# A change to a kernel

A Trainium2 kernel in Tile for eight cores. Each change is traced through the code before it is run; then its result is given, and at the end why.

## The inputs

From the reference program:

~~~python
D_MODEL = 1024
BATCH = 1
SEQ = 1024
DEPTH = 2
N_META = 16
HEAD_DIM = 64
A_Q_HEADS = D_MODEL // HEAD_DIM
A_KV_HEADS = A_Q_HEADS // 4
IDX_HEADS = 8
IDX_DIM = 64
B_HEADS = D_MODEL // HEAD_DIM
D_FF = 4 * D_MODEL
BLOCK = 128
TOPK_MAX = 256
ROPE_THETA = 10000.0
EPS = 1e-6
N_A = DEPTH // 2
N_B = DEPTH - N_A
A_Q_W = A_Q_HEADS * HEAD_DIM
A_KV_W = A_KV_HEADS * HEAD_DIM
IDX_Q_W = IDX_HEADS * IDX_DIM
A_SPLITS = (A_Q_W, A_Q_W + A_KV_W, A_Q_W + 2 * A_KV_W,
            A_Q_W + 2 * A_KV_W + IDX_Q_W, A_Q_W + 2 * A_KV_W + IDX_Q_W + IDX_DIM)
A_IN_W = A_SPLITS[-1] + IDX_HEADS
B_W = B_HEADS * HEAD_DIM
KV_IN_W = 2 * B_W + B_HEADS
kernel_name = "yoco_dsa_fox_hybrid"
_drawn_inputs = setup_float32
def setup_float32(seed: int = 0) -> dict:
    key = jax.random.key(0)
    ks = jax.random.split(key, 18)
    def dense(k, shape, fan_in, scale=1.0):
        return jax.random.normal(k, shape, jnp.float32) * (scale * fan_in ** -0.5)
    def gain(k, shape):
        return 1.0 + 0.02 * jax.random.normal(k, shape, jnp.float32)
    kv_kv = dense(ks[11], (D_MODEL, 2 * B_W), D_MODEL)
    kv_f = dense(ks[17], (D_MODEL, B_HEADS), D_MODEL, 0.25)
    return {
        "x": jax.random.normal(ks[0], (BATCH, SEQ, D_MODEL), jnp.float32),
        "meta_tokens": jax.random.normal(ks[1], (N_META, D_MODEL), jnp.float32),
        "attn_norm": gain(ks[2], (DEPTH, D_MODEL)),
        "mlp_norm": gain(ks[3], (DEPTH, D_MODEL)),
        "mlp_w1": dense(ks[4], (DEPTH, D_MODEL, D_FF), D_MODEL),
        "mlp_w2": dense(ks[5], (DEPTH, D_FF, D_MODEL), D_FF),
        "a_w_in": dense(ks[6], (N_A, D_MODEL, A_IN_W), D_MODEL),
        "a_q_gain": gain(ks[7], (N_A, HEAD_DIM)),
        "a_k_gain": gain(ks[8], (N_A, HEAD_DIM)),
        "a_w_out": dense(ks[9], (N_A, A_Q_W, D_MODEL), A_Q_W),
        "kv_norm": gain(ks[10], (D_MODEL,)),
        "kv_w": jnp.concatenate([kv_kv, kv_f], axis=1),
        "kv_f_bias": jax.random.uniform(ks[12], (B_HEADS,), jnp.float32, 1.0, 4.0),
        "kv_k_gain": gain(ks[13], (HEAD_DIM,)),
        "b_w_q": dense(ks[14], (N_B, D_MODEL, B_W), D_MODEL),
        "b_q_gain": gain(ks[15], (N_B, HEAD_DIM)),
        "b_w_out": dense(ks[16], (N_B, B_W, D_MODEL), B_W),
    }
def setup_float32(seed=0):
    import zlib
    import numpy as np
    out = dict(_drawn_inputs(seed))
    spreads = {}
    factors = {'attn_norm': 3.578,
     'a_q_gain': 8.0,
     'a_k_gain': 8.0,
     'kv_norm': 8.0,
     'kv_k_gain': 8.0,
     'b_q_gain': 8.0}
    for name, (base, spread) in spreads.items():
        noise = np.random.default_rng([zlib.crc32(name.encode()), seed]).standard_normal(out[name].shape)
        drawn = base * np.exp(spread * noise) if base else spread * noise
        out[name] = __import__('jax').numpy.asarray(drawn.astype(out[name].dtype))
    for name, factor in factors.items():
        out[name] = (out[name] * factor).astype(out[name].dtype)
    return out
def setup_inputs():
    return {k: jnp.asarray(v).astype(jnp.bfloat16) for k, v in setup_float32(0).items()}
~~~

## The kernel

This version passes the check below. Parts that the changes do not touch are left out, as marked.

~~~python
from contextlib import ExitStack
import numpy as np
from concourse import mybir
import concourse.bass as bass
F16 = mybir.dt.float16
BF = mybir.dt.bfloat16
F32 = mybir.dt.float32
ALU = mybir.AluOpType
ACT = mybir.ActivationFunctionType
AX = mybir.AxisListType
G8 = [list(range(8))]
DBG = None
# ... lines 13 to 17 left out
def _tables():
    T = 1040
# ... lines 20 to 36 left out
    perm = np.zeros((128, 128), np.float32)
    for m in range(128):
        if m % 64 < 32:
            perm[m + 32, m] = -1.0
        else:
# ... lines 42 to 48 stand in the diff
    V, S, PL, PE = nc.vector, nc.scalar, nc.gpsimd, nc.tensor
    pid = nc.partition_id()
    cs_np, rw_np, mats_np = _tables()
    cs_d = nc.inline_tensor(cs_np)
    rw_d = nc.inline_tensor(rw_np)
    eye_d = nc.inline_tensor(np.eye(128, dtype=np.float32))
    mats_d = nc.inline_tensor(mats_np)
    x, meta = ins["x"], ins["meta_tokens"]
    win = ins["a_w_in"]
    out = outs[0]
    pers = tc.sbuf_pool(name="pers", bufs=1)
    wp_ = tc.sbuf_pool(name="wpool", bufs=11)
    with ExitStack() as ctx:
        pp = ctx.enter_context(pers)
        wp = ctx.enter_context(wp_)
        wchain = []
        wpools = {"a": wp}
        def dep(i, j, why):
            tc.add_manual_dep(i.ins, j.ins.name, mybir.DependencyInfo(mybir.DependencyClass.Sync, mybir.DependencyReason.DATA), reason=why)
        def wload(dst, src, after=None):
            i = nc.sync.dma_start(out=dst, in_=src)
            if len(wchain) >= 2:
                dep(i, wchain[-2], "pace")
            if after is not None:
                dep(i, after, "gate")
            wchain.append(i)
# ... lines 75 to 80 stand in the diff
        eyet = pp.tile([128, 128], F32, name="eyet")
        eye = eyet[:]
# ... lines 83 to 85 left out
        xm = pp.tile([2, 1024], BF, name="xm")
        nc.scalar.dma_start(out=xm[:], in_=meta[bass.ds(pid * 2, 2), :])
        wkiwi = pp.tile([128, 8, 72], BF, name="wkiwi")
        wI = wtile()
        wIv = wI[:].rearrange("p (c n) -> p c n", c=8)
# ... lines 91 to 109 stand in the diff
        kvr = ins["kv_w"].rearrange("(c p) n -> p c n", p=128)
        wf = pp.tile([128, 8, 16], BF, name="wf")
# ... lines 112 to 117 left out
        def load_w2(l, b, pool="a", after=None):
            t = wtile(pool)
            v = t[:].rearrange("p (f n) -> p f n", f=4)
            wload(v, ins["mlp_w2"][l].rearrange("(f p) n -> p f n", p=128)[:, 4 * b : 4 * b + 4, :], after)
            return v
        eyeb = pp.tile([128, 128], BF, name="eyeb")
# ... lines 124 to 137 left out
        gA = pp.tile([128, 16], F32, name="gA")
        gB = pp.tile([128, 28], F32, name="gB")
# ... lines 140 to 146 stand in the diff
        with tc.sbuf_pool(name="L0", bufs=1) as p0:
            oT = p0.tile([128, 8, 130], F16, name="oT")
            kT = p0.tile([128, 4, 1040], F16, name="kT")
            vaug = p0.tile([128, 9, 4, 128], F16, name="vaug")
            qhi = p0.tile([128, 16, 130], F16, name="qhi")
            q2 = p0.tile([68, 16, 130], F16, name="q2")
# ... lines 153 to 159 stand in the diff
                    wps = ps.tile([128, 512], F32, name="wps", tag="sm")
                    for _ in range(10):
                        PE.matmul(wps[:], lhsT=onesb[:, 0:128], rhs=onesb[:], start=True, stop=True)
                    s2 = pi.tile([128, 2], F32, name="s2")
                    V.memset(s2[:], 1.0)
# ... lines 165 to 171 stand in the diff
                    xps = ps.tile([128, 8, 128], BF, name="xps", tag="sm")
                    for c in range(8):
# ... lines 174 to 203 left out
                    def proj(dst, w, col0, ncol, n):
                        for c in range(8):
                            for hl in range(2):
                                PE.matmul(dst, lhsT=w[:, c, col0 : col0 + ncol], rhs=xhl[:, hl, c, 0:n], start=c == 0 and hl == 0, stop=c == 7 and hl == 1)
# ... lines 208 to 213 left out
                    kia = pi.tile([64, 130], F32, name="kia")
                    V.tensor_tensor(kia[:], ki32[:], cst[0:64, 0, :], ALU.mult)
# ... lines 216 to 247 stand in the diff
                            PE.matmul(wips[:], lhsT=xhl[:, hl, c, 0:128], rhs=wkiwi[:, c, 64:72], start=c == 0 and hl == 0, stop=c == 7 and hl == 1)
                    aw = pi.tile([128, 8], F32, name="aw")
# ... lines 250 to 280 stand in the diff
                    w1 = [load_w1(0, b) for b in range(8)]
                    w2 = [load_w2(0, 0)]
                    gps2 = ps.tile([128, 28], BF, name="gps2", tag="sm")
                    PE.transpose(gps2[:], grow[:], eyeb[0:28, 0:28])
                    S.copy(gB[:], gps2[:])
# ... lines 286 to 319 stand in the diff
                        V.tensor_tensor(kcat[64:128, e::2, :], kr[64 * e : 64 * e + 64, :, :], kcat[0:64, e::2, :], ALU.subtract)
                    inc = cc.remote_dma_broadcast_einops(kall[:], kcat[:].rearrange("p g t -> p (g t)"), remote_sem=cc.sems[1], repeat="R p f -> S p R f")
                    cc.wait_inc(cc.sems[1], inc, acquire=[kall[:]])
                    vs = pi.tile([128, 256], F16, name="vs")
                    vms = pi.tile([2, 256], F16, name="vms")
                    for (dst, a, b, n, col) in ((vs, 0, 128, 128, 0), (vms, 128, 130, 2, 1)):
# ... lines 326 to 329 left out
                        S.activation(dst[:], vp[0:n, :], ACT.Copy, scale=vr[0:n, 1, col : col + 1])
                    inc = cc.remote_dma_broadcast_einops(vall[:], vs[:], remote_sem=cc.sems[2], repeat="R (k i) f -> S (R i) k f", sizes=dict(k=8, i=16))
# ... lines 332 to 337 stand in the diff
                V.tensor_reduce(lo[:], acc, AX.X, ALU.min)
                sc = pi.tile([128, 1048], F32, name="sc")
# ... lines 340 to 379 left out
                v8 = pi.tile([128, 8], F32, name="v8")
                V.max(v8[:], sc[:, 0:1040])
# ... lines 382 to 398 stand in the diff
                PL.tensor_copy(vaug[0:16, 0, :, 0:64], vmall[:].rearrange("p (g d) -> p g d", g=4))
                S.copy(eyeh[:], eye)
                S.activation(neyeb[:], eye, ACT.Copy, scale=-1.0)
                S.copy(blkb[:], blk)
                S.copy(fb[:], fbb[:])
            wp2 = ctx.enter_context(tc.sbuf_pool(name="wpool2", bufs=4, side="right"))
            wpools["b"] = wp2
            w2 += [load_w2(0, b, "b") for b in range(1, 5)]
            with tc.sbuf_pool(name="L0a", bufs=2) as pa, tc.psum_pool(name="psB", bufs=2) as ps:
                k2 = pa.tile([68, 4, 1040], F16, name="k2", bufs=1)
                V.memset(k2[64:68, :, :], 64.0)
                for g in range(4):
                    S.copy(k2[0:64, g, :], kT[0:64, g, :])
                eye4 = pa.tile([128, 4, 128], BF, name="eye4", bufs=1)
                V.tensor_copy(eye4[:], eyeb[:].unsqueeze(1).to_broadcast([128, 4, 128]))
# ... lines 414 to 420 stand in the diff
                    V.tensor_tensor(mt[:], msp[:], B[:, 0:16].unsqueeze(1).to_broadcast([128, 4, 16]), ALU.add)
# ... lines 422 to 451 stand in the diff
                    S.activation(rl4[:], pv[64:128, :, :], ACT.Ln)
                    S.activation(rl4[:], rl4[:], ACT.Exp, scale=-1.0)
                    for e in range(2):
                        V.tensor_tensor(oT[64 * e : 64 * e + 64, 2 * g : 2 * g + 2, 0:128], pv[0:64, e::2, :], rl4[:, e::2, :], ALU.mult)
                def meta_queries():
                    mm = pa.tile([8, 16], F32, name="mm")
                    V.tensor_scalar(mm[:], iot[0:8, 0:16], rwt[0:8, 3:4], NEG, ALU.is_gt, ALU.mult)
                    qmh = pa.tile([128, 32], F16, name="qmh")
# ... lines 460 to 466 stand in the diff
                    sm = pa.tile([8, 4, 16], F32, name="sm")
                    V.tensor_tensor(sm[:], psm[:], mm[:].unsqueeze(1).to_broadcast([8, 4, 16]), ALU.add)
# ... lines 469 to 471 left out
                    S.activation(sm[:], sm[:], ACT.Exp)
                    V.tensor_reduce(mxm[:], sm[:], AX.X, ALU.add)
# ... lines 474 to 485 stand in the diff
                        V.tensor_copy(oT[64 * e : 64 * e + 64, :, 128:130].rearrange("p (g b) t -> p g b t", g=4), pvm[:, :, e::2, :])
                max_pass(0)
# ... lines 488 to 494 left out
                attend(3)
# ... lines 496 to 502 stand in the diff
                    V.tensor_tensor(hT[:, a : a + 2, :], op[:], xT[:, a : a + 2, :], ALU.add)
# ... lines 504 to 545 left out
        with tc.sbuf_pool(name="M0", bufs=1) as pm, tc.psum_pool(name="psC", bufs=4) as ps:
# ... lines 547 to 555 left out
        with tc.sbuf_pool(name="L1", bufs=1) as p1:
# ... lines 557 to 561 left out
            kt = p1.tile([128, 1040], F16, name="kt1")
            qt = p1.tile([128, 1024], F16, name="qt1")
# ... lines 564 to 575 stand in the diff
                    uk = pa.tile([128, 8, 130], F16, name="uk")
# ... lines 577 to 603 left out
                    ab = pa.tile([16, 130], F32, name="ab")
                    S.activation(ab[:], fp[:], ACT.Abs, bias=fb[:])
                    S.activation(ab[:], ab[:], ACT.Exp, scale=-1.0)
                    S.activation(ab[:], ab[:], ACT.Ln, bias=1.0)
# ... lines 608 to 613 stand in the diff
                    cc.wait_inc(cc.sems[0], inc, acquire=[kall[:]])
                    qsend = pa.tile([128, 8, 128], F16, name="qsend")
                    qkproj(wQ1, uq, 128, g8q[:], qsend)
                    inc = cc.remote_dma_broadcast_einops(qall[:], qsend[:], remote_sem=cc.sems[1], rearrange="R p S f -> S p R f")
                    cc.wait_inc(cc.sems[1], inc, acquire=[qall[:]])
# ... lines 619 to 625 left out
                    inc = cc.remote_dma_broadcast_einops(vall[:], vsend[:], remote_sem=cc.sems[2], rearrange="R p S f -> S p R f")
                    cc.wait_inc(cc.sems[2], inc, acquire=[vall[:]])
                    def order(dst, src, meta=True):
                        if meta:
                            i_ = V.tensor_copy(dst[:, 16:1040].rearrange("p (k R i) -> p k R i", k=8, R=8), src[:, :, 0:128].rearrange("p R (k i) -> p k R i", k=8))
# ... lines 631 to 634 left out
                    lft = pa.tile([16, 1040], F32, name="lft")
# ... lines 636 to 653 stand in the diff
                    g_v = order(vt[:], vall[:])
# ... lines 655 to 667 left out
                with tc.sbuf_pool(name="L1b", bufs=2) as pa, tc.psum_pool(name="psE", bufs=2) as ps:
                    osend = pa.tile([128, 8, 128], F16, name="osend", bufs=1)
                    hs = [slice(0, 64), slice(64, 128)]
# ... lines 671 to 698 stand in the diff
                    for hf in range(2):
                        pv = [ps.tile([128, 512], F32, name="pv%d" % e, tag="pv") for e in range(2)]
                        last = 4 * hf + 4
                        for ch in range(last + 1):
                            nk = 16 if ch == 0 else 128
# ... lines 704 to 710 stand in the diff
                                dgv = dgs[2 * hf + e][:].rearrange("p k q -> p (k q)")
# ... lines 712 to 714 left out
                            for e in range(2):
                                pt = pa.tile([128, 512], BF, name="pt1", bufs=4)
# ... lines 717 to 724 left out
                    inc = cc.remote_dma_broadcast_einops(oall[:], osend[:], remote_sem=cc.sems[4], rearrange="R p S f -> S p R f")
                    cc.wait_inc(cc.sems[4], inc, acquire=[oall[:]])
# ... lines 727 to 737 left out
        with tc.sbuf_pool(name="M1", bufs=1) as pm, tc.psum_pool(name="psG", bufs=3) as ps:
# ... lines 739 to 741 left out
            with tc.collective(replica_groups=G8, shared_outs=[yall[:]], sems=len(pieces)) as cc:
                zT = mlp_up(pm, ps, 1, 128, w1b)
                ov = out[0].rearrange("(k r i) d -> k i r d", k=8, r=8)
                for pi_, (a, b) in enumerate(pieces):
# ... lines 746 to 752 left out
                    inc = cc.remote_dma_broadcast_einops(yv[pi_], ys[:, 0 : b - a], remote_sem=cc.sems[pi_], repeat="R p f -> S p R f")
                    cc.wait_inc(cc.sems[pi_], inc, acquire=[yv[pi_]])
                    for k in range(8):
                        (nc.sync if k % 2 else nc.scalar).dma_start(out=ov[k, :, :, a:b], in_=yv[pi_][16 * k : 16 * k + 16])
~~~

## The check

Each version is built for the chip and then run in the instruction-level simulator with its race detector on. The run must end, and the outputs must be finite and agree with the reference within bounds. A version can fail by a data race, a semaphore race, a deadlock, NaN or inf, wrong values, a read of memory that it has not written, or a refusal by the build. The simulator fills memory that was never written with NaN and refuses most reads of bytes that still belong to an earlier tile. Tile gives a tile its slot at its first write; tiles of one tag take their slots in the order in which the code first writes them, while other ready work may be reordered; a deadlock over slots is found when the kernel is built.

## Change 1, to the kernel above

~~~diff
--- before.py
+++ after.py
@@ -42,7 +42,7 @@
             perm[m - 32, m] = 1.0
     blk = np.kron(np.eye(2), np.ones((64, 64))).astype(np.float32) / 64.0
     maskT = np.where(p[:, None] > p[None, :], NEG, 0.0).astype(np.float32)
-    mats = np.stack([perm, blk, perm, maskT, maskT.T], axis=1)
+    mats = np.stack([perm, blk, maskT, maskT.T], axis=1)
     return cs, rw, np.ascontiguousarray(mats)
 def kernel(tc, ins, outs):
     nc = tc.nc
@@ -75,6 +75,7 @@
             return i
         def wtile(pool="a"):
             return wpools[pool].tile([128, 4096], BF, name="w", tag="w")
+        S.preload_act_table_set("natural_log_exp_and_others")
         xn = pp.tile([128, 1024], BF, name="xn")
         xv = x.rearrange("b (k r i) d -> b k r i d", k=8, r=8, i=16)
         nc.sync.dma_start(out=xn[:], in_=xv[0, :, bass.ds(pid, 1), :, :])
@@ -91,19 +92,19 @@
         wrows = win[0].rearrange("(c p) n -> p c n", p=128)
         nc.sync.dma_start(out=wkiwi[:], in_=wrows[:, :, 2048:2120])
         cst = pp.tile([128, 2, 130], F32, name="cst")
+        mats = pp.tile([128, 4, 128], F32, name="mats")
+        nc.scalar.dma_start(out=mats[:, 0:2, :], in_=mats_d[:, 0:2, :])
         nc.scalar.dma_start(out=cst[:], in_=cs_d[bass.ds(pid, 1), :, :, :])
-        mats = pp.tile([128, 5, 128], F32, name="mats")
-        nc.scalar.dma_start(out=mats[:, 0:2, :], in_=mats_d[:, 0:2, :])
         perm, blk = mats[:, 0, :], mats[:, 1, :]
         for hh in range(2):
             nc.sync.dma_start(out=wIv[:, :, 256 * hh : 256 * hh + 256], in_=wrows[:, :, 1536 + 256 * hh : 1792 + 256 * hh])
         rwt = pp.tile([128, 6], F32, name="rwt")
-        nc.scalar.dma_start(out=rwt[:], in_=rw_d[bass.ds(pid, 1), :, :])
+        nc.gpsimd.dma_start(out=rwt[:], in_=rw_d[bass.ds(pid, 1), :, :])
         grow = pp.tile([28, 128], BF, name="grow")
         for i, ap in enumerate((ins["a_q_gain"][0:1, :], ins["a_k_gain"][0:1, :], ins["b_q_gain"][0:1, :], ins["kv_k_gain"].rearrange("(o d) -> o d", o=1))):
-            nc.scalar.dma_start(out=grow[24 + i : 25 + i, :].rearrange("o (e d) -> o e d", e=2), in_=ap.unsqueeze(1).to_broadcast([1, 2, 64]))
-        nc.scalar.dma_start(out=grow[0:16, :], in_=ins["mlp_norm"].rearrange("l (c p) -> (l c) p", p=128))
-        nc.scalar.dma_start(out=grow[16:24, :], in_=ins["kv_norm"].rearrange("(c p) -> c p", p=128))
+            nc.gpsimd.dma_start(out=grow[24 + i : 25 + i, :].rearrange("o (e d) -> o e d", e=2), in_=ap.unsqueeze(1).to_broadcast([1, 2, 64]))
+        nc.gpsimd.dma_start(out=grow[0:16, :], in_=ins["mlp_norm"].rearrange("l (c p) -> (l c) p", p=128))
+        nc.gpsimd.dma_start(out=grow[16:24, :], in_=ins["kv_norm"].rearrange("(c p) -> c p", p=128))
         wKV = wtile()
         wKVv = wKV[:].rearrange("p (c n) -> p c n", c=8)
         wload(wKVv, wrows[:, :, 1024:1536])
@@ -140,7 +141,6 @@
         hT = pp.tile([128, 8, 130], F32, name="hT")
         xT = pp.tile([128, 8, 130], BF, name="xT")
         iot = pp.tile([128, 1040], F32, name="iot")
-        S.preload_act_table_set("natural_log_exp_and_others")
         def rsqrt_act(dst, src, n, scale=1.0, bias=None):
             S.activation(dst, src, ACT.Ln, scale=scale, bias=epst[:n, :] if bias is None else bias)
             S.activation(dst, dst, ACT.Exp, scale=-0.5)
@@ -153,7 +153,7 @@
             B = p0.tile([128, 1040], BF, name="B")
             vmall = p0.tile([16, 256], F16, name="vmall")
             with tc.sbuf_pool(name="L0i", bufs=1) as pi, tc.psum_pool(name="psA", bufs=2) as ps:
-                kiall = pi.tile([128, 8, 130], F16, name="kiall")
+                kiall = pi.tile([128, 8, 260], F16, name="kiall")
                 kall = pi.tile([128, 8, 520], F16, name="kall")
                 vall = pi.tile([128, 8, 256], F16, name="vall")
                 with tc.collective(replica_groups=G8, shared_outs=[kiall[:], kall[:], vall[:], vmall[:]], sems=4) as cc:
@@ -165,7 +165,7 @@
                     jk = pi.tile([128, 1040], BF, name="jk", tag="jk", bufs=2)
                     S.activation(jk[:, 0:1024], xn[:], ACT.Square, accum_out=s2[:, 0:1])
                     jk2 = pi.tile([128, 1040], BF, name="jk2", tag="jk", bufs=2)
-                    S.activation(jk2[0:2, 0:1024], xm[:], ACT.Square, accum_out=s2[0:2, 1:2])
+                    V.scalar_tensor_tensor(jk2[0:2, 0:1024], xm[:], 1.0, xm[:], ALU.mult, ALU.mult, accum_out=s2[0:2, 1:2])
                     gps = ps.tile([128, 16], BF, name="gps", tag="sm")
                     PE.transpose(gps[:], growA[:], eyeb[0:16, 0:16])
                     V.tensor_copy(gA[:], gps[:])
@@ -216,32 +216,13 @@
                     kib = pi.tile([64, 130], F32, name="kib")
                     V.tensor_tensor(kib[:], kirot[:], cst[0:64, 1, :], ALU.mult)
                     V.tensor_tensor(kia[:], kia[:], kib[:], ALU.add)
-                    kicat = pi.tile([128, 130], F16, name="kicat")
-                    V.tensor_copy(kicat[0:64, :], kia[:])
-                    V.tensor_tensor(kicat[64:128, :], kia[:], kicat[0:64, :], ALU.subtract)
-                    inc = cc.remote_dma_broadcast_einops(kiall[:], kicat[:], remote_sem=cc.sems[0], repeat="R p f -> S p R f")
+                    kicat = pi.tile([128, 2, 130], F16, name="kicat")
+                    V.tensor_copy(kicat[0:64, 0, :], kia[:])
+                    S.copy(kicat[64:128, 0, :], kia[:])
+                    V.tensor_tensor(kicat[0:64, 1, :], kia[:], kicat[0:64, 0, :], ALU.subtract)
+                    g_ki = V.tensor_copy(kicat[64:128, 1, :], kicat[0:64, 1, :])
+                    inc = cc.remote_dma_broadcast_einops(kiall[:], kicat[:].rearrange("p a f -> p (a f)"), remote_sem=cc.sems[0], repeat="R p f -> S p R f")
                     cc.wait_inc(cc.sems[0], inc, acquire=[kiall[:]])
-                    qips = ps.tile([128, 4, 128], F32, name="qips", tag="sm")
-                    for j in range(4):
-                        proj(qips[:, j, :], wIv, 128 * j, 128, 128)
-                    qi32 = pi.tile([128, 4, 128], F32, name="qi32")
-                    S.copy(qi32[:], qips[:])
-                    qirot = ps.tile([128, 4, 128], F32, name="qirot", tag="sm")
-                    PE.matmul(qirot[:], lhsT=perm, rhs=qi32[:], start=True, stop=True)
-                    cosb = cst[:, 0:1, 0:128].to_broadcast([128, 4, 128])
-                    sinb = cst[:, 1:2, 0:128].to_broadcast([128, 4, 128])
-                    qib = pi.tile([128, 4, 128], F32, name="qib", tag="t4", bufs=4)
-                    V.tensor_tensor(qi32[:], qi32[:], cosb, ALU.mult)
-                    V.tensor_tensor(qib[:], qirot[:], sinb, ALU.mult)
-                    V.tensor_tensor(qi32[:], qi32[:], qib[:], ALU.add)
-                    qidh = pi.tile([128, 8, 128], F16, name="qidh")
-                    qidl = pi.tile([128, 8, 128], F16, name="qidl")
-                    for e in range(2):
-                        s_ = qi32[64 * e : 64 * e + 64, :, :]
-                        S.copy(qidh[0:64, e::2, :], s_)
-                        S.copy(qidh[64:128, e::2, :], s_)
-                        V.tensor_tensor(qidl[0:64, e::2, :], s_, qidh[64 * e : 64 * e + 64, e::2, :], ALU.subtract)
-                        V.tensor_copy(qidl[64:128, e::2, :], qidl[0:64, e::2, :])
                     wips = ps.tile([128, 8], F32, name="wips", tag="sm")
                     for c in range(8):
                         for hl in range(2):
@@ -250,31 +231,51 @@
                     S.activation(aw[:], wips[:], ACT.Abs)
                     sg = pi.tile([128, 8], F32, name="sg")
                     S.activation(sg[:], wips[:], ACT.Sign)
-                    def reorder(eng, dst, src, a, meta_too=True):
-                        i_ = eng.tensor_copy(dst[:, 16:1040].rearrange("p (k R i) -> p k R i", k=8, R=8), src[:, :, a : a + 128].rearrange("p R (k i) -> p k R i", k=8))
+                    qih = pi.tile([128, 4, 128], F16, name="qih")
+                    qil = pi.tile([128, 4, 128], F16, name="qil")
+                    for j in range(4):
+                        qips = ps.tile([128, 128], F32, name="qips", tag="sm")
+                        proj(qips[:], wIv, 128 * j, 128, 128)
+                        qi32 = pi.tile([128, 128], F32, name="qi32", bufs=2)
+                        S.copy(qi32[:], qips[:])
+                        qirot = ps.tile([128, 128], F32, name="qirot", tag="sm")
+                        PE.matmul(qirot[:], lhsT=perm, rhs=qi32[:], start=True, stop=True)
+                        qia = pi.tile([128, 128], F32, name="qia", bufs=2)
+                        V.tensor_tensor(qia[:], qi32[:], cst[:, 0, 0:128], ALU.mult)
+                        qib = pi.tile([128, 128], F32, name="qib", bufs=2)
+                        V.tensor_tensor(qib[:], qirot[:], cst[:, 1, 0:128], ALU.mult)
+                        V.tensor_tensor(qia[:], qia[:], qib[:], ALU.add)
+                        S.copy(qih[:, j, :], qia[:])
+                        V.tensor_tensor(qil[:, j, :], qia[:], qih[:, j, :], ALU.subtract)
+                    def reorder(eng, dst, src, a):
+                        eng.tensor_copy(dst[:, 16:1040].rearrange("p (k R i) -> p k R i", k=8, R=8), src[:, :, a : a + 128].rearrange("p R (k i) -> p k R i", k=8))
                         eng.tensor_copy(dst[:, 0:16].rearrange("p (R i) -> p R i", R=8), src[:, :, a + 128 : a + 130])
-                        return i_
-                    kiT = pi.tile([128, 1040], F16, name="kiT")
-                    g_ki = reorder(V, kiT, kiall, 0)
+                    kih = pi.tile([128, 1040], F16, name="kih")
+                    kil = pi.tile([128, 1040], F16, name="kil")
+                    reorder(V, kih, kiall, 0)
+                    reorder(V, kil, kiall, 130)
                     accw = pi.tile([128, 1048], F32, name="accw")
                     acc = accw[:, 0:1040]
-                    for h in range(8):
-                        lp = ps.tile([128, 1536], F32, name="lp", tag="big")
+                    for j in range(4):
+                        lp = [ps.tile([128, 1536], F32, name="lp%d" % e, tag="big") for e in range(2)]
                         for a, b in ((0, 512), (512, 1024), (1024, 1040)):
-                            PE.matmul(lp[:, a:b], lhsT=qidh[:, h, :], rhs=kiT[:, a:b], start=True, stop=False)
-                            PE.matmul(lp[:, a:b], lhsT=qidl[:, h, :], rhs=kiT[:, a:b], start=False, stop=True)
-                        rl = pi.tile([128, 1040], F32, name="rl", tag="t4", bufs=4)
-                        S.activation(rl[:], lp[:, 0:1040], ACT.Relu, scale=aw[:, h : h + 1])
-                        if h == 0:
-                            V.tensor_scalar(acc, rl[:], sg[:, 0:1], None, ALU.mult)
-                        else:
-                            V.scalar_tensor_tensor(acc, rl[:], sg[:, h : h + 1], acc, ALU.mult, ALU.add)
+                            for i_, (qq, kk) in enumerate(((qih, kih), (qih, kil), (qil, kih))):
+                                for e in range(2):
+                                    PE.matmul(lp[e][:, a:b], lhsT=qq[64 * e : 64 * e + 64, j, :], rhs=kk[64 * e : 64 * e + 64, a:b], start=i_ == 0, stop=i_ == 2)
+                        for e in range(2):
+                            h = 2 * j + e
+                            rl = pi.tile([128, 1040], F32, name="rl", tag="t4", bufs=4)
+                            S.activation(rl[:], lp[e][:, 0:1040], ACT.Relu, scale=aw[:, h : h + 1])
+                            if h == 0:
+                                V.tensor_scalar(acc, rl[:], sg[:, 0:1], None, ALU.mult)
+                            else:
+                                V.scalar_tensor_tensor(acc, rl[:], sg[:, h : h + 1], acc, ALU.mult, ALU.add)
                     wQ = [wtile(), wtile()]
                     for b in range(2):
                         wload(wQ[b][:].rearrange("p (c n) -> p c n", c=8), wrows[:, :, 512 * b : 512 * b + 512], g_ki)
                     wload(wf[:], kvr[:, :, 2048:2064])
                     wload(fbb[:], ins["kv_f_bias"].rearrange("(h o) -> h o", o=1))
-                    wload(mats[:, 2:5, :], mats_d[:, 2:5, :])
+                    wload(mats[:, 2:4, :], mats_d[:, 2:4, :])
                     wO = [wtile(), wtile()]
                     for b in range(2):
                         wload(wO[b][:].rearrange("p (c n) -> p c n", c=4), ins["a_w_out"][0].rearrange("(c p) n -> p c n", p=128)[:, 4 * b : 4 * b + 4, :])
@@ -286,34 +287,32 @@
                     PL.iota(iot[:], [[1, 1040]], base=0, channel_multiplier=0, allow_small_or_imprecise_dtypes=True)
                     PL.memset(vaug[:], 1.0)
                     PL.tensor_scalar(eyeeps[:], eye, EPS, 1.0, ALU.mult, ALU.mult)
-                    def qk(nch, n, w, gcol, gscale, tag):
-                        raw = pi.tile([128, 8, 130], F32, name="raw" + tag, tag="t4", bufs=4)
-                        sqt = pi.tile([128, 8, 130], F32, name="sqt" + tag, tag="t4", bufs=4)
-                        g = pi.tile([128, 1], F32, name="g" + tag)
-                        S.activation(g[:], gB[:, gcol : gcol + 1], ACT.Copy, scale=gscale)
+                    def qk(j0, nch, w, g, tag):
+                        raw = pi.tile([128, 4, 130], F32, name="raw" + tag, tag="raw", bufs=2)
+                        sqt = pi.tile([128, 4, 130], F32, name="sqt" + tag, tag="sqt", bufs=1)
+                        scl = pi.tile([128, 4, 130], F32, name="scl" + tag, tag="scl", bufs=2)
                         for a in range(0, nch, 2):
                             qps = ps.tile([128, 2, 130], F32, name="qps", tag="sm")
-                            for j in range(a, a + 2):
-                                proj(qps[:, j - a, :], w[j // 4], 128 * (j % 4), 128, 130)
+                            for j in range(j0 + a, j0 + a + 2):
+                                proj(qps[:, j - j0 - a, :], w[j // 4], 128 * (j % 4), 128, 130)
                             S.activation(sqt[:, a : a + 2, :], qps[:], ACT.Square)
-                            S.activation(raw[:, a : a + 2, :], qps[:], ACT.Copy, scale=g[:])
-                        scl = pi.tile([128, 8, 130], F32, name="scl" + tag, tag="t4", bufs=4)
-                        for a in range(0, nch, 2):
+                            S.activation(raw[:, a : a + 2, :], qps[:], ACT.Copy, scale=g)
                             st = ps.tile([128, 2, 130], F32, name="nst", tag="sm")
                             PE.matmul(st[:], lhsT=blk, rhs=sqt[:, a : a + 2, :], start=True, stop=False)
                             PE.matmul(st[:], lhsT=eyeeps[:], rhs=vbc.unsqueeze(1).to_broadcast([128, 2, 130]), start=False, stop=True)
                             S.activation(scl[:, a : a + 2, :], st[:], ACT.Ln)
-                        S.activation(scl[:, 0:nch, :], scl[:, 0:nch, :], ACT.Exp, scale=-0.5)
-                        PL.tensor_tensor(raw[:, 0:nch, :], raw[:, 0:nch, :], scl[:, 0:nch, :], ALU.mult)
-                        for a in range(0, nch, 2):
+                            S.activation(scl[:, a : a + 2, :], scl[:, a : a + 2, :], ACT.Exp, scale=-0.5)
+                            PL.tensor_tensor(raw[:, a : a + 2, :], raw[:, a : a + 2, :], scl[:, a : a + 2, :], ALU.mult)
                             rt = ps.tile([128, 2, 130], F32, name="nrt", tag="sm")
                             PE.matmul(rt[:], lhsT=perm, rhs=raw[:, a : a + 2, :], start=True, stop=True)
                             S.copy(scl[:, a : a + 2, :], rt[:])
-                        PL.tensor_tensor(raw[:, 0:nch, :], raw[:, 0:nch, :], cst[:, 0:1, :].to_broadcast([128, nch, 130]), ALU.mult)
-                        PL.tensor_tensor(scl[:, 0:nch, :], scl[:, 0:nch, :], cst[:, 1:2, :].to_broadcast([128, nch, 130]), ALU.mult)
-                        PL.tensor_tensor(raw[:, 0:nch, :], raw[:, 0:nch, :], scl[:, 0:nch, :], ALU.add)
+                            PL.tensor_tensor(raw[:, a : a + 2, :], raw[:, a : a + 2, :], cst[:, 0:1, :].to_broadcast([128, 2, 130]), ALU.mult)
+                            PL.tensor_tensor(scl[:, a : a + 2, :], scl[:, a : a + 2, :], cst[:, 1:2, :].to_broadcast([128, 2, 130]), ALU.mult)
+                            PL.tensor_tensor(raw[:, a : a + 2, :], raw[:, a : a + 2, :], scl[:, a : a + 2, :], ALU.add)
                         return raw[:, 0:nch, :]
-                    kr = qk(2, 130, [wKVv], 25, 1.0, "k")
+                    g8 = pi.tile([128, 1], F32, name="g8")
+                    S.activation(g8[:], gB[:, 24:25], ACT.Copy, scale=0.125)
+                    kr = qk(0, 2, [wKVv], gB[:, 25:26], "k")
                     kcat = pi.tile([128, 4, 130], F16, name="kcat")
                     for e in range(2):
                         PL.tensor_copy(kcat[0:64, e::2, :], kr[64 * e : 64 * e + 64, :, :])
@@ -332,6 +331,14 @@
                     cc.wait_inc(cc.sems[2], inc, acquire=[vall[:]])
                     inc = cc.remote_dma_broadcast_einops(vmall[:], vms[:], remote_sem=cc.sems[3], repeat="R p f -> S (R p) f")
                     cc.wait_inc(cc.sems[3], inc, acquire=[vmall[:]])
+                wQv = [w_[:].rearrange("p (c n) -> p c n", c=8) for w_ in wQ]
+                for j0 in (0, 4):
+                    qr = qk(j0, 4, wQv, g8[:], "q")
+                    for e in range(2):
+                        qs = slice(2 * j0 + e, 2 * j0 + 8, 2)
+                        S.copy(qhi[0:64, qs, :], qr[64 * e : 64 * e + 64, :, :])
+                        PL.tensor_copy(qhi[64:128, qs, :], qr[64 * e : 64 * e + 64, :, :])
+                        PL.tensor_tensor(q2[0:64, qs, :], qr[64 * e : 64 * e + 64, :, :], qhi[64 * e : 64 * e + 64, qs, :], ALU.subtract)
                 cb = pi.tile([128, 1040], BF, name="cb")
                 V.tensor_scalar(cb[:], iot[:], rwt[:, 0:1], -1e30, ALU.is_gt, ALU.mult)
                 lo = pi.tile([128, 1], F32, name="lo")
@@ -382,17 +389,12 @@
                 r8 = pi.tile([128, 1], F32, name="r8")
                 V.tensor_scalar(r8[:], chi[:], -1.0, 256.0, ALU.mult, ALU.add)
                 V.tensor_tensor(r8[:], r8[:], rwt[:, 1:2], ALU.min)
-                g8 = pi.tile([128, 8], F32, name="g8")
-                V.tensor_scalar(g8[:], iot[:, 0:8], r8[:], 6e30, ALU.is_ge, ALU.mult)
-                V.scalar_tensor_tensor(v8[:], g8[:], -3e30, v8[:], ALU.add, ALU.max)
+                g8v = pi.tile([128, 8], F32, name="g8v")
+                V.tensor_scalar(g8v[:], iot[:, 0:8], r8[:], 6e30, ALU.is_ge, ALU.mult)
+                V.scalar_tensor_tensor(v8[:], g8v[:], -3e30, v8[:], ALU.add, ALU.max)
                 s3 = accw
                 V.match_replace(s3[:], v8[:], sc[:], 9e30)
                 V.scalar_tensor_tensor(B[:], s3[:, 0:1040], 5e30, mw[:], ALU.is_lt, ALU.mult)
-                qr = qk(8, 130, [w_[:].rearrange("p (c n) -> p c n", c=8) for w_ in wQ], 24, 0.125, "q")
-                for e in range(2):
-                    S.copy(qhi[0:64, e::2, :], qr[64 * e : 64 * e + 64, :, :])
-                    PL.tensor_copy(qhi[64:128, e::2, :], qr[64 * e : 64 * e + 64, :, :])
-                    PL.tensor_tensor(q2[0:64, e::2, :], qr[64 * e : 64 * e + 64, :, :], qhi[64 * e : 64 * e + 64, e::2, :], ALU.subtract)
                 for g in range(4):
                     reorder(PL, kT[:, g, :], kall, 130 * g)
                 PL.tensor_copy(vaug[:, 1:9, :, 0:64], vall[:].rearrange("p k (g d) -> p k g d", g=4))
@@ -414,7 +416,7 @@
                 junk = pa.tile([128, 1024], BF, name="junk", bufs=1)
                 def max_pass(g):
                     m4 = pa.tile([128, 4], F32, name="m4")
-                    msp = ps.tile([128, 4, 16], F32, name="msp", tag="ms", bufs=1)
+                    msp = ps.tile([128, 4, 16], F32, name="msp", tag="st", bufs=6)
                     for hh in range(4):
                         PE.matmul(msp[:, hh, :], lhsT=qhi[:, 4 * g + hh, 0:128], rhs=kT[:, g, 0:16], start=True, stop=True)
                     mt = pa.tile([128, 4, 16], F32, name="mt")
@@ -422,30 +424,31 @@
                     mt2 = pa.tile([128, 4], F32, name="mt2")
                     V.tensor_reduce(mt2[:], mt[:], AX.X, ALU.max)
                     for hh in range(4):
-                        sp = ps.tile([128, 1024], F32, name="sp", tag="big")
                         for a in range(2):
-                            PE.matmul(sp[:, 512 * a : 512 * a + 512], lhsT=qhi[:, 4 * g + hh, 0:128], rhs=kT[:, g, 16 + 512 * a : 528 + 512 * a], start=True, stop=True)
-                        V.tensor_tensor_reduce(out=junk[:], in0=sp[:], in1=B[:, 16:1040], scale=1.0, scalar=-3e38, op0=ALU.add, op1=ALU.max, accum_out=m4[:, hh : hh + 1])
+                            sp = ps.tile([128, 512], F32, name="sp", tag="st", bufs=6)
+                            PE.matmul(sp[:], lhsT=qhi[:, 4 * g + hh, 0:128], rhs=kT[:, g, 16 + 512 * a : 528 + 512 * a], start=True, stop=True)
+                            prev = mt2 if a == 0 else m4
+                            V.tensor_tensor_reduce(out=junk[:, 0:512], in0=sp[:], in1=B[:, 16 + 512 * a : 528 + 512 * a], scale=1.0, scalar=prev[:, hh : hh + 1], op0=ALU.add, op1=ALU.max, accum_out=m4[:, hh : hh + 1])
                     mb = pa.tile([128, 4], BF, name="mb")
-                    V.tensor_tensor(mb[:], m4[:], mt2[:], ALU.max)
+                    V.tensor_copy(mb[:], m4[:])
                     mh = pa.tile([128, 4], F16, name="mh")
                     V.tensor_scalar(mh[:], mb[:], -1.0 / 64.0, None, ALU.mult)
-                    mtp = ps.tile([4, 128], F16, name="mtp", tag="ms", bufs=1)
+                    mtp = ps.tile([4, 128], F16, name="mtp", tag="st", bufs=6)
                     PE.transpose(mtp[:], mh[:], eyeh[:])
                     V.tensor_tensor(q2[64:68, 4 * g : 4 * g + 4, 0:128], mtp[:].unsqueeze(1).to_broadcast([4, 4, 128]), eyet[0:4, 0:4].unsqueeze(2).to_broadcast([4, 4, 128]), ALU.mult)
                 def attend(g):
-                    pv = ps.tile([128, 4, 128], F32, name="pv", tag="pv", bufs=1)
+                    pv = ps.tile([128, 4, 128], F32, name="pv", tag="pv", bufs=2)
                     for ch in range(9):
                         j = ch - 1
                         c0 = 0 if ch == 0 else 16 + 128 * j
                         nk = 16 if ch == 0 else 128
                         q0 = 0 if ch == 0 else 16 * j
-                        st = ps.tile([128, 4, 128], F32, name="st", tag="st")
+                        st = ps.tile([128, 4, 128], F32, name="st", tag="st", bufs=6)
                         sv = st[0:nk, :, q0:128]
                         PE.matmul(sv, lhsT=kT[:, g, c0 : c0 + nk], rhs=qhi[:, 4 * g : 4 * g + 4, q0:128], start=True, stop=False)
                         PE.matmul(sv, lhsT=B[:, c0 : c0 + nk], rhs=eye4[:, :, q0:128], start=False, stop=False)
                         PE.matmul(sv, lhsT=k2[:, g, c0 : c0 + nk], rhs=q2[:, 4 * g : 4 * g + 4, q0:128], start=False, stop=True)
-                        pt = pa.tile([128, 4, 128], BF, name="pt", bufs=3)
+                        pt = pa.tile([128, 4, 128], BF, name="pt", bufs=4)
                         S.activation(pt[0:nk, :, q0:128], sv, ACT.Exp)
                         PE.matmul(pv[:, :, q0:128], lhsT=vaug[0:nk, ch, g, :], rhs=pt[0:nk, :, q0:128], start=ch == 0, stop=ch == 8)
                     rl4 = pa.tile([64, 4, 128], F32, name="rl4")
@@ -460,7 +463,7 @@
                     V.tensor_copy(qmh[:].rearrange("p (h t) -> p h t", t=2), qhi[:, :, 128:130])
                     qml = pa.tile([64, 32], F16, name="qml")
                     V.tensor_copy(qml[:].rearrange("p (h t) -> p h t", t=2), q2[0:64, :, 128:130])
-                    psm = ps.tile([8, 4, 16], F32, name="psm", tag="st")
+                    psm = ps.tile([8, 4, 16], F32, name="psm", tag="st", bufs=6)
                     for g in range(4):
                         PE.matmul(psm[:, g, :], lhsT=qmh[:, 8 * g : 8 * g + 8], rhs=kT[:, g, 0:16], start=True, stop=False)
                         PE.matmul(psm[:, g, :], lhsT=qml[:, 8 * g : 8 * g + 8], rhs=kT[0:64, g, 0:16], start=False, stop=True)
@@ -474,12 +477,12 @@
                     V.reciprocal(mxm[:], mxm[:])
                     pmn = pa.tile([8, 4, 16], F16, name="pmn")
                     V.tensor_tensor(pmn[:], sm[:], mxm[:].unsqueeze(2).to_broadcast([8, 4, 16]), ALU.mult)
-                    pmt = ps.tile([16, 4, 8], F16, name="pmt", tag="st")
+                    pmt = ps.tile([16, 4, 8], F16, name="pmt", tag="st", bufs=6)
                     for g in range(4):
                         PE.transpose(pmt[:, g, :], pmn[:, g, :], eyeh[0:8, 0:8])
                     pmts = pa.tile([16, 4, 8], F16, name="pmts")
                     V.tensor_copy(pmts[:], pmt[:])
-                    pvm = ps.tile([64, 4, 4, 2], F32, name="pvm", tag="st")
+                    pvm = ps.tile([64, 4, 4, 2], F32, name="pvm", tag="st", bufs=6)
                     for g in range(4):
                         PE.matmul(pvm[:, g, :, :], lhsT=vmall[:, 64 * g : 64 * g + 64], rhs=pmts[:, g, :], start=True, stop=True)
                     for e in range(2):
@@ -496,7 +499,7 @@
                 if DBG:
                     DBG(tc, "oT", oT[:]); DBG(tc, "kT", kT[:]); DBG(tc, "qhi", qhi[:]); DBG(tc, "B", B[:])
                 for a in range(0, 8, 2):
-                    op = ps.tile([128, 2, 130], F32, name="op", tag="st")
+                    op = ps.tile([128, 2, 130], F32, name="op", tag="st", bufs=6)
                     for dd in range(2):
                         for c in range(8):
                             PE.matmul(op[:, dd, :], lhsT=wO[c // 4][:].rearrange("p (c n) -> p c n", c=4)[:, c % 4, 128 * (a + dd) : 128 * (a + dd) + 128], rhs=oT[:, c, :], start=c == 0, stop=c == 7)
@@ -564,12 +567,15 @@
             va1 = p1.tile([128, 9, 2, 128], F16, name="va1")
             PL.memset(va1[:], 1.0)
             maskb = p1.tile([128, 2, 128], BF, name="maskb")
-            V.tensor_copy(maskb[:], mats[:, 3:5, :])
+            V.tensor_copy(maskb[:], mats[:, 2:4, :])
             one16 = p1.tile([16, 1040], F32, name="one16")
+            sel48 = p1.tile([48, 2], F16, name="sel48")
+            PL.memset(sel48[:], 0.0)
+            for hl in range(2):
+                V.tensor_scalar(sel48[32 * hl : 32 * hl + 16, :], rwt[0:16, 4:6], 16.0, None, ALU.mult)
             PL.memset(one16[:], 1.0)
             cbt = p1.tile([128, 2, 1040], F32, name="cbt")
             nck = p1.tile([128, 9, 2], F32, name="nck")
-            sel = rwt[0:16, 4:6]
             with tc.collective(replica_groups=G8, shared_outs=[kall[:], qall[:], vall[:], lall[:], oall[:]], sems=5) as cc:
                 with tc.sbuf_pool(name="L1a", bufs=1) as pa, tc.psum_pool(name="psD", bufs=3) as ps:
                     r = rstd_bc(pa, ps, 130, "u")
@@ -608,6 +614,7 @@
                     fz = pa.tile([16, 130], F32, name="fz")
                     V.tensor_scalar(fz[:], fp[:], fb[:], 0.0, ALU.add, ALU.min)
                     V.tensor_tensor(ab[:], ab[:], fz[:], ALU.subtract)
+                    V.tensor_scalar(ab[:], ab[:], 1.0 / 16.0, None, ALU.mult)
                     inc = cc.remote_dma_broadcast_einops(lall[:], ab[:], remote_sem=cc.sems[3], repeat="R p f -> S p R f")
                     cc.wait_inc(cc.sems[3], inc, acquire=[lall[:]])
                     inc = cc.remote_dma_broadcast_einops(kall[:], ksend[:], remote_sem=cc.sems[0], rearrange="R p S f -> S p R f")
@@ -636,18 +643,22 @@
                     order(lft[:], lall[:])
                     c16 = pa.tile([16, 1040], F32, name="c16")
                     V.tensor_tensor_scan(c16[:], one16[:], lft[:], 0.0, ALU.mult, ALU.add)
+                    c48 = pa.tile([48, 1040], F16, name="c48")
+                    PL.memset(c48[:], 0.0)
+                    V.tensor_copy(c48[0:16, :], c16[:])
+                    V.tensor_tensor(c48[32:48, :], c16[:], c48[0:16, :], ALU.subtract)
                     order(kt[:], kall[:])
                     order(qt[:], qall[:], False)
                     for e in range(2):
                         for (a, b) in ((0, 512), (512, 1024), (1024, 1040)):
                             cp = ps.tile([128, 512], F32, name="cp1", tag="mm")
-                            PE.matmul(cp[:, 0 : b - a], lhsT=sel[:, e : e + 1].to_broadcast([16, 128]), rhs=c16[:, a:b], start=True, stop=True)
+                            PE.matmul(cp[:, 0 : b - a], lhsT=sel48[:, e : e + 1].to_broadcast([48, 128]), rhs=c48[:, a:b], start=True, stop=True)
                             S.copy(cbt[:, e, a:b], cp[:, 0 : b - a])
                     np_ = ps.tile([128, 9, 2], F32, name="np1", tag="st")
                     for ch in range(9):
                         nk = 16 if ch == 0 else 128
                         c0 = 0 if ch == 0 else 128 * ch - 112
-                        PE.matmul(np_[0:nk, ch, :], lhsT=c16[:, c0 : c0 + nk], rhs=sel, start=True, stop=True)
+                        PE.matmul(np_[0:nk, ch, :], lhsT=c48[:, c0 : c0 + nk], rhs=sel48[:], start=True, stop=True)
                     V.tensor_copy(nck[:, 1:9, :], np_[:, 1:9, :])
                     V.tensor_copy(nck[0:16, 0, :], np_[0:16, 0, :])
                     vt = pa.tile([128, 1040], F16, name="vt")
@@ -671,28 +682,34 @@
                     dgs = []
                     for hf in range(2):
                         mo = [pa.tile([128, 4], F32, name="mo%d" % e) for e in range(2)]
-                        msp = [ps.tile([128, 4, 16], F32, name="msp%d" % e, tag="st") for e in range(2)]
+                        mr = [pa.tile([128, 4], F32, name="mr%d" % e) for e in range(2)]
+                        msp = [ps.tile([128, 4, 16], F32, name="msp%d" % e, tag="st", bufs=6) for e in range(2)]
+                        for kk in range(4):
+                            k = 4 * hf + kk
+                            for e in range(2):
+                                PE.matmul(msp[e][:, kk, :], lhsT=qt[hs[e], 128 * k : 128 * k + 128], rhs=kt[hs[e], 0:16], start=True, stop=True)
+                        for e in range(2):
+                            mt = pa.tile([128, 4, 16], F32, name="mt1")
+                            V.tensor_tensor(mt[:], msp[e][:], cbt[:, e : e + 1, 0:16].to_broadcast([128, 4, 16]), ALU.add)
+                            V.tensor_reduce(mr[e][:], mt[:], AX.X, ALU.max)
                         for kk in range(4):
                             k = 4 * hf + kk
                             n = 128 * (k + 1)
-                            sp = [ps.tile([128, 1024], F32, name="sp%d" % e, tag="sA") for e in range(2)]
                             for a in range(0, n, 512):
                                 b = min(n, a + 512)
+                                sp = [ps.tile([128, 512], F32, name="sp%d" % e, tag="st", bufs=6) for e in range(2)]
                                 for e in range(2):
-                                    PE.matmul(sp[e][:, a:b], lhsT=qt[hs[e], 128 * k : 128 * k + 128], rhs=kt[hs[e], 16 + a : 16 + b], start=True, stop=b < n)
-                            for e in range(2):
-                                PE.matmul(sp[e][:, 128 * k : n], lhsT=eyeb[:], rhs=maskb[:, 1, :], start=False, stop=True)
-                                PE.matmul(msp[e][:, kk, :], lhsT=qt[hs[e], 128 * k : 128 * k + 128], rhs=kt[hs[e], 0:16], start=True, stop=True)
-                            for e in range(2):
-                                junk = pa.tile([128, 1024], BF, name="junk1")
-                                V.tensor_tensor_reduce(out=junk[:, 0:n], in0=sp[e][:, 0:n], in1=cbt[:, e, 16 : 16 + n], scale=1.0, scalar=-3e38, op0=ALU.add, op1=ALU.max, accum_out=mo[e][:, kk : kk + 1])
+                                    PE.matmul(sp[e][:, 0 : b - a], lhsT=qt[hs[e], 128 * k : 128 * k + 128], rhs=kt[hs[e], 16 + a : 16 + b], start=True, stop=b < n)
+                                if b == n:
+                                    for e in range(2):
+                                        PE.matmul(sp[e][:, 128 * k - a : n - a], lhsT=eyeb[:], rhs=maskb[:, 1, :], start=False, stop=True)
+                                for e in range(2):
+                                    prev = mr[e] if a == 0 else mo[e]
+                                    junk = pa.tile([128, 512], BF, name="junk1")
+                                    V.tensor_tensor_reduce(out=junk[:, 0 : b - a], in0=sp[e][:, 0 : b - a], in1=cbt[:, e, 16 + a : 16 + b], scale=1.0, scalar=prev[:, kk : kk + 1], op0=ALU.add, op1=ALU.max, accum_out=mo[e][:, kk : kk + 1])
                         for e in range(2):
-                            mt = pa.tile([128, 4, 16], F32, name="mt1")
-                            V.tensor_tensor(mt[:], msp[e][:], cbt[:, e : e + 1, 0:16].to_broadcast([128, 4, 16]), ALU.add)
-                            mr = pa.tile([128, 4], F32, name="mr1")
-                            V.tensor_reduce(mr[:], mt[:], AX.X, ALU.max)
                             mb = pa.tile([128, 4], BF, name="mb1")
-                            V.tensor_tensor(mb[:], mo[e][:], mr[:], ALU.max)
+                            V.tensor_copy(mb[:], mo[e][:])
                             dg = pa.tile([128, 4, 128], BF, name="dg%d" % e)
                             V.tensor_tensor(dg[:], neyeb[:].unsqueeze(1).to_broadcast([128, 4, 128]), mb[:].unsqueeze(2).to_broadcast([128, 4, 128]), ALU.mult)
                             dgs.append(dg)
@@ -704,7 +721,7 @@
                             c0 = 0 if ch == 0 else 128 * ch - 112
                             q0 = max(0, 128 * (ch - 1) - 512 * hf)
                             dia = ch > 4 * hf
-                            st = [ps.tile([128, 512], F32, name="st%d" % e, tag="st") for e in range(2)]
+                            st = [ps.tile([128, 512], F32, name="st%d" % e, tag="st", bufs=6) for e in range(2)]
                             for e in range(2):
                                 PE.matmul(st[e][0:nk, q0:512], lhsT=kt[hs[e], c0 : c0 + nk], rhs=qt[hs[e], 512 * hf + q0 : 512 * hf + 512], start=True, stop=False)
                             for e in range(2):
~~~

### Trace

1. The diff in order.
 - `mats` goes from five planes to four; the masks move to 2:4.
 - The activation-table preload moves earlier; the `rwt` and `grow` loads move to the gpsimd queue.
 - `kiall` widens to 260 columns. The `xm` square-sum moves to VectorE.
 - `kicat` becomes [128,2,130] and `g_ki` becomes its last copy. The index queries become `qih`/`qil`, and the keys `kih`/`kil`.
 - `lp` becomes a pair per j, on row halves.
 - `qk` works in pairs of chunks with tags `raw`, `sqt`, `scl` instead of `t4`. The query call moves ahead of the top-k.
 - psB and psE put scores on `st` with bufs=6. Max passes chain through `scalar=prev`.
 - Layer 1 uses `c48`/`sel48` in fp16, with a 1/16 scale.

2. Mats. Planes are now perm, blk, maskT, maskT.T. `mats[:, 0:2, :]` feeds perm and blk; `wload(mats[:, 2:4, :], ...)` writes the masks, and `maskb` copies 2:4. All three agree.

3. Index keys. `kicat[0:64, 0]` and `[64:128, 0]` both get fp16(kia). `[0:64, 1]` gets the remainder and is copied to 64:128. The flattened 260 columns match `kiall`. `reorder(V, kih, kiall, 0)` reads 0:128 and 128:130; `reorder(V, kil, kiall, 130)` reads 130:258 and 258:260. `reorder` no longer returns anything, and `g_ki`, used as `after`, now comes from the copy. Names close.

4. Index scores. For j=0, e=1, `qih[64:128, 0, :]` is head 1 against `kih[64:128]`; j=3 gives heads 6 and 7. Three products give hh, hl, lh; only lo·lo is lost. Could the two row tiles collide in a bank? Each `lp` is 1536 fp32, three banks, in its own tile, so the e=0 and e=1 writes are in disjoint banks. psA holds 2·3 + 2 `sm` = 8 banks. No conflict there.

5. `qk`. The key call fills `raw[:, 0:2]` and returns only that. For j0=4, j runs 4..7, so `w[j // 4]` is `wQv[1]`, and `qs` = 8+e, 10+e, 12+e, 14+e, which is head 2j+e. In a trip `qps`, `st`, `rt` rotate over two `sm` slots; `rt` needs `qps` read by Square and Copy, both earlier. `sqt` with one slot waits only on earlier matmuls. The third `raw` takes the key's slot after the `kcat` reads, which do not depend on it. No cycle. `g8` is written before use, and the later tile is renamed `g8v`.

6. psB and psE. `st` tiles are at most 2 KiB: six banks, plus two `pv`, is eight. In the chain at a=0 `prev` is `mt2` (or `mr`), at a=1 `m4` (or `mo`), already written for that column. In layer 1, n=640 (k=4) gives a=0 with b=512, then a=512 with b=640; the mask goes to `sp[0:128]` of the second tile, stop=b<n being True on the first and False on the second. Correct.

7. `c48`. Rows 0:16 are the high part, 32:48 the remainder, 16:32 zero by memset; `sel48` holds 16·sel on both. The 1/16 on `ab` is undone by 16. Starts at 0 and 32 are quadrant starts. Whether another reader of `c16` lies in lines 655-667 is not visible.

8. `scalar_tensor_tensor(..., accum_out=s2[0:2, 1:2])`. The Trainium skill does not say which operation its accumulator applies; nothing printed decides it, so no finding is drawn from this.

9. Space while L0i is open. The removed `t4` sharing is replaced by separate slots, so does the total still fit? Bytes per partition, printed tiles only.
 - wpool: 4096·2·11 = 90112.
 - L0: oT 2080, kT 8320, vaug 9216, qhi 4160, q2 4160, B 2080, vmall 512 = 30528.
 - pers: eyet 512, xn 2048, xm 2048, wkiwi 1152, cst 1040, mats 2048, rwt 24, grow 256, wf 256, eyeb 256, gA 64, gB 112, hT 4160, xT 2080, iot 4160 = 20216.
 - L0i: kiall 4160, kall 8320, vall 4096, jk 2·2080 = 4160, kia+kib 1040, kicat 520, qih+qil 2048, qi32+qia+qib 3·2·512 = 3072, kih+kil 4160, accw 4192, t4 4·4160 = 16640, raw 4160, sqt 2080, scl 4160, kcat 1040, vs+vms 1024, cb 2080, sc 4192 = 71144.
 Total 212000, small [128,8] and [128,1] tiles aside.

10. The Trainium skill's SBUF page gives 224 KiB active less a 16 KiB descriptor scratch, about 208 KiB = 212992 bytes. That leaves about 990 bytes. Among the tiles whose allocation is left out but whose names are used in printed lines are `onesb` (rhs of a [128,512] matmul, 1024 bytes at bf16), `xhl` (2·8·130 elements, 4160 bytes at two bytes each), `mw` (1040 columns, 2080), `eyeh`, `neyeb`, `blkb` (256 each), `ki32` (520). Even if `xhl` and `mw` shared a tag already counted, `onesb` plus the three 256-byte matrices is 1792, more than what is left.

11. Does the same sum refuse the earlier version? Its L0i has kiall 2080, kicat 260, qi32 2048, qidh+qidl 4096, kiT 2080, and `qib`, `raw`, `sqt`, `scl` inside `t4`: 57348. With mats at 2560 the total is 198716, some 14 KB below the limit, enough for the tiles of step 10 (about 8.6 KB). The growth is 71144 − 57348 = 13796, less 512 for mats. So the count agrees with that version passing and puts the new one several KB over.

12. Does any pool close first? L0i, L0, `pers` and wpool are all open together; `wpool2` opens only after L0i ends. The moved query `qk` sits inside L0i, so `raw`, `sqt` and `scl` (10400 bytes) are held beside `t4`, still four slots for `rl`.

13. Weighing. Arithmetic, names, banks and slot order close in the printed lines. The SBUF total is met first, at build time and on every schedule, and it stands on printed sizes plus names certain to be resident. Uncertainty rests on the exact usable limit and on unseen tags. Forecast: the build is expected to refuse the kernel for lack of SBUF space in L0i.

Verdict before the run: the build refuses it (chance of passing: 36 in 100).

### Result

The version was refused by the build.

~~~text
ValueError: Not enough space for pool "L0i" with 79.125 kb per partition, max_allocated=0 in MemoryType.SB. There was 66.90625 kb per partition left
Pool allocated at kernel.py:155
~~~

## Trying a fix

Steps 9 to 12 found this: `L0i` asks 79.125 kb where 66.90625 kb is left, 12512 bytes over. Private `raw`, `sqt`, `scl` (10400 bytes) and `qi32`, `qia`, `qib` (3072) stand beside four `t4` slots. Sharing `t4` again frees 13472 bytes and keeps the new computation.

~~~diff
--- before.py
+++ after.py
@@ -237,11 +237,11 @@
                         qips = ps.tile([128, 128], F32, name="qips", tag="sm")
                         proj(qips[:], wIv, 128 * j, 128, 128)
-                        qi32 = pi.tile([128, 128], F32, name="qi32", bufs=2)
+                        qi32 = pi.tile([128, 128], F32, name="qi32", tag="t4", bufs=4)
                         S.copy(qi32[:], qips[:])
                         qirot = ps.tile([128, 128], F32, name="qirot", tag="sm")
                         PE.matmul(qirot[:], lhsT=perm, rhs=qi32[:], start=True, stop=True)
-                        qia = pi.tile([128, 128], F32, name="qia", bufs=2)
+                        qia = pi.tile([128, 128], F32, name="qia", tag="t4", bufs=4)
                         V.tensor_tensor(qia[:], qi32[:], cst[:, 0, 0:128], ALU.mult)
-                        qib = pi.tile([128, 128], F32, name="qib", bufs=2)
+                        qib = pi.tile([128, 128], F32, name="qib", tag="t4", bufs=4)
                         V.tensor_tensor(qib[:], qirot[:], cst[:, 1, 0:128], ALU.mult)
                         V.tensor_tensor(qia[:], qia[:], qib[:], ALU.add)
@@ -289,7 +289,7 @@
                     PL.tensor_scalar(eyeeps[:], eye, EPS, 1.0, ALU.mult, ALU.mult)
                     def qk(j0, nch, w, g, tag):
-                        raw = pi.tile([128, 4, 130], F32, name="raw" + tag, tag="raw", bufs=2)
-                        sqt = pi.tile([128, 4, 130], F32, name="sqt" + tag, tag="sqt", bufs=1)
-                        scl = pi.tile([128, 4, 130], F32, name="scl" + tag, tag="scl", bufs=2)
+                        raw = pi.tile([128, 4, 130], F32, name="raw" + tag, tag="t4", bufs=4)
+                        sqt = pi.tile([128, 4, 130], F32, name="sqt" + tag, tag="t4", bufs=4)
+                        scl = pi.tile([128, 4, 130], F32, name="scl" + tag, tag="t4", bufs=4)
                         for a in range(0, nch, 2):
                             qps = ps.tile([128, 2, 130], F32, name="qps", tag="sm")
~~~

`L0i` should fall by about 13.16 kb to 65.97 kb, roughly 0.94 kb below what is left, since a `t4` slot keeps its 4160 bytes. In code order at most three of the moved tiles are live together, so four slots should close no cycle. The risks are a left-out long-lived `t4` tile, and a fault of space or values in later pools that this refusal hid. Chance of passing: 77 in 100.

The patched version passed the check.

The run confirms that the pools now fit and that four `t4` slots close no cycle; the patched version was not run on a chip. The patch cures the fault for the check, by 960 bytes. It gives up the separate slots of six tile names, which now take turns with `rl`. "Sharing `t4` again" holds for `raw`, `sqt`, `scl` and `qib`; `qi32` had its own space before and `qia` is new. The hunks were tested only together.

## Why change 1 failed

A pool has to fit, with `bufs` slots for every tag, in the space left beside the open pools, as the message's two totals show. Tiles under one tag share slots of the largest size; a new tag adds its own. Before the change the query and key scratch sat in slots that `rl` needed anyway. That protected it narrowly: by the printed growth, only about 770 bytes were spare. The change adds 10400 bytes for `raw`, `sqt` and `scl`, 4160 for the wider `kiall` and the second key tile, and 260 for `kicat`; the index-query tiles shrink by 1024 in all.

On a chip. The build refuses this version, so no program exists and nothing reaches a chip.

The trace in hindsight. The forecast was right. Steps 9 to 11 decided it: printed tiles of 212000 bytes, unlisted residents, and a difference of 13796 less 512 against the passing version; all recount. Step 10 leaned on tiles whose sizes are not printed; its list is 8552 bytes, whereas the reported pool alone holds 9880 bytes more than its printed tiles. Step 11's "several KB over" is 12512 bytes in the message, which does not print the usable limit itself. The refusal does not test the doubt of step 8 about `accum_out`; the patched version keeps that line and passed.

To carry over. When a change adds or widens tiles, takes them out of a shared tag into tags of their own, or raises `bufs`, difference the pool's bytes against the passing version and compare with the spare space beside every enclosing open pool.
